# A change to a kernel

A Trainium2 kernel in Tile. Each change is traced through the code before it is run; then its result is given, and at the end why.

## The inputs

From the reference program:

~~~python
D_MODEL = 1024
BATCH = 1
SEQ = 512
DEPTH = 2
RW_HEADS = 8
RW_HEAD_DIM = 64
RW_WIDTH = RW_HEADS * RW_HEAD_DIM
RW_DECAY_RANK = 64
RW_ICLR_RANK = 64
RW_GATE_RANK = 128
RW_COLS = 3 * RW_WIDTH + RW_DECAY_RANK + RW_ICLR_RANK + RW_GATE_RANK
RW_GN_EPS = 64e-5
RET_HEADS = 4
RET_QK_DIM = 64
RET_V_DIM = 128
RET_QK_WIDTH = RET_HEADS * RET_QK_DIM
RET_V_WIDTH = RET_HEADS * RET_V_DIM
RET_COLS = 2 * RET_QK_WIDTH + 2 * RET_V_WIDTH
RET_CHUNK = 128
ROPE_BASE = 10000.0
SG_GROUPS = 4
SG_CHUNK = 128
SG_WIDTH = 512
SG_GROUP_DIM = SG_WIDTH // SG_GROUPS
SG_COLS = 2 * SG_WIDTH
N_BRANCH = 3
BRANCH_WIDTH = 512
GATE_COLS = N_BRANCH * D_MODEL
IN_COLS = RW_COLS + RET_COLS + SG_COLS + GATE_COLS
D_FF = 2816
CONV_WIDTH = 3
EPS = 1e-6
kernel_name = "hybrid_rwkv7_retention_sgu_gated_merge"
~~~

The reference program's inputs, by name, type and shape:

~~~text
x: float32 [1, 512, 1024]
norm1_g: float32 [2, 1024]
w_in: float32 [2, 1024, 7424]
rw_mu: float32 [2, 1792]
rw_w0: float32 [2, 512]
rw_w_up: float32 [2, 64, 512]
rw_a0: float32 [2, 512]
rw_a_up: float32 [2, 64, 512]
rw_g_up: float32 [2, 128, 512]
rw_k_k: float32 [2, 512]
rw_k_a: float32 [2, 512]
rw_r_k: float32 [2, 8, 64]
rw_lnx_g: float32 [2, 8, 64]
rw_lnx_b: float32 [2, 8, 64]
sg_ln_g: float32 [2, 512]
sg_ln_b: float32 [2, 512]
sg_w_s: float32 [2, 4, 128, 128]
sg_b: float32 [2, 4, 128]
w_branch: float32 [2, 3, 512, 1024]
w_out: float32 [2, 1024, 1024]
norm2_g: float32 [2, 1024]
ffn_w_up: float32 [2, 1024, 5632]
ffn_conv_w: float32 [2, 3, 5632]
ffn_conv_b: float32 [2, 5632]
ffn_w_down: float32 [2, 2816, 1024]
final_g: float32 [1024]
~~~

## The kernel

This version passes the check below. Parts that the changes do not touch are left out, as marked.

~~~python
import math
from contextlib import ExitStack
import numpy as np
import concourse.bass as bass
from concourse import mybir
F32 = mybir.dt.float32
F32R = mybir.dt.float32r
AF = mybir.ActivationFunctionType
ALU = mybir.AluOpType
AX = mybir.AxisListType
ADD, SUB, MUL, POW, MAX = ALU.add, ALU.subtract, ALU.mult, ALU.pow, ALU.max
L = 2
D = 1024
S = 512
NC = 4
# ... lines 16 to 34 stand in the diff
class Emit:
    def __init__(self, ctx, tc, a):
# ... lines 37 to 50 stand in the diff
        self.cnt += 1
        return f"{s}_{self.cnt}"
    def u(self, shape=(128, 512), dt=F32, n="u"):
        return self.up.tile(list(shape), dt, name=self.nm(n), tag="u")
    def acc(self, shape=(128, 512)):
        return self.pa.tile(list(shape), F32, name=self.nm("acc"), tag="acc")
    def sm(self, shape=(128, 512)):
        return self.ps.tile(list(shape), F32, name=self.nm("sm"), tag="sm")
    def fs(self, shape=(128, 512)):
        return self.pf.tile(list(shape), F32, name=self.nm("fs"), tag="fs")
    def small(self, shape, n="s", bufs=None):
        kw = {} if bufs is None else {"bufs": bufs}
        return self.sp.tile(list(shape), F32, name=self.nm(n), tag=n, **kw)
    def rw(self, shape, n, bufs):
        return self.rwp.tile(list(shape), F32, name=self.nm(n), tag=n, bufs=bufs)
    def r(self, shape=(128, 512), dt=F32, n="r"):
        return self.rg.tile(list(shape), dt, name=self.nm(n), tag="r")
    def wunit(self, src, n=512):
        nc = self.nc
        raw = self.wp.tile([128, 512], F32, name=self.nm("wr"), tag="wr")
        hi = self.wp.tile([128, 512], F32R, name=self.nm("wh"), tag="wh")
        lo = self.wp.tile([128, 512], F32R, name=self.nm("wl"), tag="wl")
# ... lines 73 to 77 left out
    def split(self, src, al=None):
        al = al or self.u
        hi, lo = al(dt=F32R, n="hi"), al(dt=F32R, n="lo")
        self.nc.scalar.copy(hi, src)
        self.nc.vector.tensor_tensor(lo, src, hi, op=SUB)
        return hi, lo
    def mm3(self, ps, w, x, start, stop):
        (wh, wl), (xh, xl) = w, x
        mm = self.nc.tensor.matmul
        mm(ps, wh, xl, start=start, stop=False)
        mm(ps, wh, xh, start=False, stop=False)
        mm(ps, wl, xh, start=False, stop=stop)
# ... lines 90 to 98 left out
    def colF(self, l, idx):
        ps = self.acc()
        self.matF(ps, self.a["wall"][l, idx], self.h)
        return ps
    def blkT(self, l, idx):
        nc = self.nc
        pss = [self.acc((128, 2, 256)), self.acc((128, 2, 256))]
        for q in range(4):
            wh, wl = self.wunit(self.a["wall"][l, idx + q // 2][:, (q % 2) * 512:(q % 2) * 512 + 512])
            for j in range(2):
                k = 2 * q + j
                xh, xl = self.h[k]
                ws = slice(j * 256, j * 256 + 256)
# ... lines 112 to 119 left out
    def norm_add(self, st, xj, gname=None):
        nc, V = self.nc, self.nc.vector
        j = len(st["z"])
        if gname is not None:
            z = self.u(n="z")
            V.tensor_scalar(z, xj, self.p(gname, j), None, op0=MUL)
            st["z"].append(self.split(z))
        else:
            st["z"].append(None)
        sq = self.u(n="sq")
        nc.scalar.activation(sq, xj, AF.Square)
        if st["acc"] is not None:
            V.tensor_tensor(sq, st["acc"], sq, op=ADD)
        st["acc"] = sq
    def norm_new(self):
        return {"z": [], "acc": None}
    def norm_end(self, st):
        nc, V = self.nc, self.nc.vector
        pt = self.sm((128, 4))
        for c in range(NC):
            nc.tensor.matmul(pt[:, c:c + 1], st["acc"][:, c * 128:c * 128 + 128], self.c("ones")[:, 0:1], start=True, stop=True)
        ms = self.small((128, 4), "ms")
# ... lines 142 to 152 stand in the diff
        self.h = st["z"]
    def c(self, n):
        i = list(CC).index(n)
        end = list(CC.values())[i + 1] if i + 1 < len(CC) else NCC
        return self.con[:, CC[n]:end]
    def p(self, n, j):
        return self.pc[:, PC[n] + j:PC[n] + j + 1]
    def run(self):
        nc, tc, a, V = self.nc, self.tc, self.a, self.nc.vector
        self.con = self.cp.tile([128, NCC], F32, name="con")
        self.load_pc(0)
        st = self.norm_new()
        for j in range(8):
            t = self.u(n="x")
# ... lines 167 to 172 stand in the diff
            mg = self.mixer(l)
            st = self.norm_new()
            x = self.wout(l, mg, xd, st)
            self.norm_end(st)
            act = self.ffn_up(l)
            st = self.norm_new()
            x, xd = self.ffn_down(l, act, x, st)
            self.rp.__exit__(None, None, None)
        self.norm_end(st)
        for j in range(8):
            t = self.u(n="o")
            V.scalar_tensor_tensor(t, x[j], self.p("fg", j), self.rsF, op0=MUL, op1=MUL)
            nc.sync.dma_start(a["out"][:, j, :], t)
    def load_pc(self, l):
        self.pc = self.sp.tile([128, NPC], F32, name=self.nm("pc"), tag="pc")
        self.nc.scalar.dma_start(self.pc, self.a["pcols"][l])
    def mixer(self, l):
# ... lines 190 to 219 stand in the diff
            V.tensor_tensor(p, ps, self.rsF, op=MUL)
            t = self.r(n="rwc")
            A.activation(t, p, AF.Identity, scale=omu[:, m:m + 1])
# ... lines 223 to 241 stand in the diff
            rc.append(col(m))
# ... lines 243 to 267 stand in the diff
                T.matmul(pn[:, c, :], kkn[:, c * 128:c * 128 + 128], self.c("bones2"), start=True, stop=True)
            nn = self.small((128, 4, 2), "nn")
# ... lines 270 to 304 stand in the diff
        cols3(2)
        prep(1)
        cols3(3)
        prep(2)
        gd = col(13)
# ... lines 310 to 372 stand in the diff
            V.tensor_tensor(h8(y), h8(y), s1.unsqueeze(2).to_broadcast([128, 8, 64]), op=SUB)
            sq = self.r(n="ysq")
            A.activation(sq, y, AF.Square)
            s2 = self.small((128, 8), "s2")
            V.tensor_reduce(s2, h8(sq), axis=AX.X, op=ADD)
            V.tensor_scalar(s2, s2, 1.0 / 64, 64e-5, op0=MUL, op1=ADD)
            rs = self.small((128, 8), "rs8")
            nc.gpsimd.tensor_tensor(rs, s2, self.c("mhalf")[:, 0:8], op=POW)
            V.tensor_tensor(h8(y), h8(y), rs.unsqueeze(2).to_broadcast([128, 8, 64]), op=MUL)
# ... lines 382 to 452 stand in the diff
        qkF = []
        kd = []
        for blk in range(2):
            pss = self.blkT(l, 14 + 2 * blk)
            tabC, tabS = self.u((128, 4, 128)), self.u((128, 4, 128))
            nc.scalar.dma_start(tabC, a["rot"][:, 2 * blk])
            nc.scalar.dma_start(tabS, a["rot"][:, 2 * blk + 1])
            ro = []
            for hf in range(2):
                s = self.u((128, 2, 256), n="qs")
                for e in range(2):
                    A.activation(s[:, e, :], pss[hf][:, e, :], AF.Identity, scale=rsT[:, 2 * hf + e:2 * hf + e + 1])
                src = s.rearrange("p c (h e d) -> p (c h) e d", e=2, d=32)
# ... lines 466 to 470 left out
                V.tensor_tensor(ov, src, Cc.unsqueeze(2).to_broadcast([128, 8, 2, 32]), op=MUL)
                V.tensor_tensor(b[:, :, 0, :], src[:, :, 1, :], Ss, op=MUL)
                V.tensor_tensor(b[:, :, 1, :], src[:, :, 0, :], Ss, op=MUL)
                V.tensor_tensor(ov[:, :, 0, :], ov[:, :, 0, :], b[:, :, 0, :], op=SUB)
                V.tensor_tensor(ov[:, :, 1, :], ov[:, :, 1, :], b[:, :, 1, :], op=ADD)
                ro.append(o)
                if blk == 1:
                    kk = self.u((128, 2, 256), n="kd")
# ... lines 479 to 481 left out
            fs = []
            for j in range(2):
                pt = self.fs()
# ... lines 485 to 505 left out
        for b in range(2):
            pss = self.blkT(l, 22 + 2 * b)
            row = []
            for hf in range(2):
# ... lines 510 to 512 left out
                th = self.u((128, 2, 256), n="sth")
# ... lines 514 to 519 left out
        for c in range(NC):
            cs = slice(c * 128, c * 128 + 128)
            scs = []
            for e in range(2):
                pS = self.fs((128, 2, 128))
                ks = slice(64 * e, 64 * e + 64)
# ... lines 526 to 528 left out
                V.tensor_tensor(sc, pS, self.c("rmask")[:, 256 * e:256 * e + 256].rearrange("p (h i) -> p h i", i=128), op=MUL)
                scs.append(sc)
            for e in range(2):
                pO = self.fs((128, 2, 128))
                ks = slice(64 * e, 64 * e + 64)
# ... lines 534 to 545 left out
                nc.gpsimd.tensor_tensor(rr, ss, self.c("mhalf")[:, 0:2], op=POW)
# ... lines 547 to 559 left out
                        V.scalar_tensor_tensor(Rn[:, j, :], R[:, j, :], self.c("rdec")[:, j:j + 1], pk[:, j, :], op0=MUL, op1=ADD)
# ... lines 561 to 563 left out
        for h in range(4):
            pt = self.fs()
# ... lines 566 to 568 left out
        self.yret = out
    def sgu(self, l):
        nc, V, A, T, a = self.nc, self.nc.vector, self.nc.scalar, self.nc.tensor, self.a
        vg = [self.u(n="sgv") for _ in range(NC)]
        for b in range(2):
            pss = self.blkT(l, 30 + 2 * b)
            for c in range(NC):
                A.activation(vg[c][:, b * 256:b * 256 + 256], pss[c // 2][:, c % 2, :], AF.Gelu, scale=self.rsT[:, c:c + 1])
            yield
        lg, lb = self.u(), self.u()
        nc.scalar.dma_start(lg, a["sglg"][l:l + 1, :].to_broadcast([128, 512]))
        nc.scalar.dma_start(lb, a["sglb"][l:l + 1, :].to_broadcast([128, 512]))
        for c in range(NC):
            st = self.small((128, 6), "bst")
            V.bn_stats(st, vg[c])
            mv = self.small((128, 2), "bmv")
            V.bn_aggr(mv, st)
            ve = self.small((128, 1), "bve")
            V.tensor_scalar(ve, mv[:, 1:2], 1e-6, None, op0=ADD)
            rs = self.small((128, 1), "brs")
            nc.gpsimd.tensor_tensor(rs, ve, self.c("mhalf")[:, 0:1], op=POW)
            V.tensor_scalar(vg[c], vg[c], mv[:, 0:1], rs[:, 0:1], op0=SUB, op1=MUL)
            V.tensor_tensor(vg[c], vg[c], lg, op=MUL)
            V.tensor_tensor(vg[c], vg[c], lb, op=ADD)
        bs = self.u((128, 4, 128))
# ... lines 594 to 600 stand in the diff
            ug = self.u(n="sgu")
            V.tensor_tensor(ug, pu, self.rsF, op=MUL)
            A.activation(ug, ug, AF.Gelu)
            pm = self.fs((128, 4, 128))
            for c in range(NC):
                T.matmul(pm[:, c, :], vg[c][:, g * 128:g * 128 + 128], ws[:, g, :], start=True, stop=True)
            t = self.u((128, 4, 128), n="sgm")
            V.tensor_tensor(t, pm, bs[:, g, :].unsqueeze(1).to_broadcast([128, 4, 128]), op=ADD)
            t2 = t.rearrange("p c i -> p (c i)")
            V.tensor_tensor(t2, t2, ug, op=MUL)
            out.append(self.split(t2, self.r))
            yield
        self.ysg = out
    def gate(self, l, br):
        out = []
        for m in range(8):
            pg = self.colF(l, 34 + br * 8 + m)
            t = self.u(n="gth")
            self.nc.vector.tensor_tensor(t, pg, self.rsF, op=MUL)
            self.nc.scalar.activation(t, t, AF.Tanh, scale=0.5)
            out.append(t)
        return out
    def merge(self, l, br, y, mg, th=None):
        nc, V = self.nc, self.nc.vector
        out = []
# ... lines 626 to 632 stand in the diff
                t = th[m]
            ps = self.acc()
            self.matF(ps, self.a["wall"][l, 58 + br * 4 + m // 2][:, (m % 2) * 512:(m % 2) * 512 + 512], y)
            V.scalar_tensor_tensor(t, t, 1.0, ps, op0=ADD, op1=MUL)
# ... lines 637 to 643 stand in the diff
        out = []
        for m in range(8):
            xi = self.u(n="xi")
            nc.sync.dma_start(xi, xd[m])
            ps = self.acc()
            self.matF(ps, self.a["wall"][l, 70 + m], mg)
            V.scalar_tensor_tensor(xi, ps, 0.5, xi, op0=MUL, op1=ADD)
            out.append(xi)
            self.norm_add(st, xi, "n2")
# ... lines 653 to 666 stand in the diff
            for j in (i, NFF + i):
                ps = self.acc()
                self.matF(ps, self.a["wall"][l, 78 + 2 * i + (j >= NFF)], self.h)
                u = self.u(n="fu")
                V.tensor_tensor(u, ps, self.rsF, op=MUL)
                t = self.u(n="cv")
                A.activation(t, u, AF.Identity, scale=self.p("cw2", j), bias=self.p("cb", j))
                V.scalar_tensor_tensor(t[:, 1:], u[:, :511], self.p("cw1", j), t[:, 1:], op0=MUL, op1=ADD)
                V.scalar_tensor_tensor(t[:, 2:], u[:, :510], self.p("cw0", j), t[:, 2:], op0=MUL, op1=ADD)
                cs.append(t)
            g, v = cs
            th = self.u(n="fth")
            A.activation(th, g, AF.Tanh, scale=0.5)
            V.scalar_tensor_tensor(th, th, 1.0, g, op0=ADD, op1=MUL)
            V.tensor_tensor(th, th, v, op=MUL)
            hi, lo = at(), at()
            A.copy(hi, th)
            V.tensor_tensor(lo, th, hi, op=SUB)
            act.append((hi, lo))
        return act
    def ffn_down(self, l, act, x, st):
        nc, V = self.nc, self.nc.vector
# ... lines 689 to 691 left out
        for m in range(8):
            ps = self.acc()
            self.matF(ps, self.a["wdn"][l, m], act)
            V.scalar_tensor_tensor(x[m], ps, 0.5, x[m], op0=MUL, op1=ADD)
            out.append(x[m])
            self.norm_add(st, x[m], "n1" if l < L - 1 else None)
            if l < L - 1:
                d = self.dp.tile([128, 512], F32, name=self.nm("xd"))
                nc.gpsimd.dma_start(d, x[m])
                xd.append(d)
        return out, xd
_INV_FREQ = [float.fromhex(s) for s in (
# ... lines 704 to 707 left out
    "0x1.1a71ec0000000p-7 0x1.a3b1680000000p-8 0x1.37d1120000000p-8 0x1.cf56460000000p-9 "
    "0x1.583e260000000p-9 0x1.ff85260000000p-10 0x1.7c0a780000000p-10 0x1.1a5b4a0000000p-10 "
    "0x1.a38fca0000000p-11 0x1.37b8240000000p-11 0x1.cf31380000000p-12 0x1.5822940000000p-12 "
    "0x1.ff5c2c0000000p-13 0x1.7bec160000000p-13 0x1.1a44b60000000p-13 0x1.a36e2e0000000p-14").split()]
def _constants():
    i = np.arange(128)
    con = {}
# ... lines 715 to 727 stand in the diff
    con["rmask"] = rm[:, [0, 2, 1, 3]].reshape(128, 512)
    con["kdec"] = np.exp((127.0 - i[:, None]) * lg[None]) * 0.125
    con["rdec"] = np.exp(128.0 * lg)[2 * np.arange(2)[None] + i[:, None] // 64]
    con["mhalf"] = np.full((128, 32), -0.5)
    c = np.concatenate([con[n] for n in CC], 1).astype(np.float32)
    ang = np.arange(S, dtype=np.float32)[:, None] * np.asarray(_INV_FREQ, np.float32)[None]
    cs = np.stack([np.cos(ang.astype(np.float64)), np.sin(ang.astype(np.float64))], 0)
    qd = np.exp((np.arange(S) % 128 + 1.0)[:, None] * lg[None])
    q = cs[:, :, None, :] * qd[None, :, :, None]
    k = np.repeat(cs[:, :, None, :], 4, 2)
    rot = np.concatenate([q, k], 0).reshape(4, 4, 128, 128).transpose(2, 0, 1, 3)
    return c, np.ascontiguousarray(rot).astype(np.float32)
def _chunks(w):
    K, N = w.shape
# ... lines 742 to 746 left out
def _layout(i):
    wall, wdn, pcols = [], [], []
    for l in range(L):
# ... lines 750 to 753 left out
        for j in range(2):
            parts.append(_tblock(w[:, RWC + 256 * j:RWC + 256 * j + 256]))
        for j in range(2):
            wv = w[:, RWC + 512 + 512 * j:RWC + 1024 + 512 * j].reshape(D, 4, 128)
            for e in range(2):
                parts.append(_tblock(wv[:, [e, e + 2]].reshape(D, 256)))
        parts.append(_chunks(w[:, b:b + 512]))
        for j in range(2):
            parts.append(_tblock(w[:, b + 512 + 256 * j:b + 768 + 256 * j]))
        parts.append(_chunks(w[:, gate0:]))
        for j in range(3):
            parts.append(_chunks(i["w_branch"][l, j]).reshape(4, 2, 128, 512).transpose(0, 2, 1, 3).reshape(4, 128, 1024))
        parts.append(_chunks(i["w_out"][l]))
# ... lines 767 to 773 stand in the diff
        pcols.append(np.concatenate([_cols(c[n]) for n in PC], 1))
    con, rot = _constants()
    return {
# ... lines 777 to 784 stand in the diff
    }
def kernel(**inputs):
    import concourse.bacc as _bacc
    import concourse.tile as _tile
    from concourse.bass_utils import run_bass_kernel_spmd as _run
    arrays = {n: np.ascontiguousarray(v) for n, v in _layout({n: np.asarray(v) for n, v in inputs.items()}).items()}
    nc = _bacc.Bacc("TRN2", target_bir_lowering=False, num_devices=1)
    args = {n: nc.dram_tensor(n, v.shape, F32, kind="ExternalInput").ap() for n, v in arrays.items()}
    args["out"] = nc.dram_tensor("out", (128, 8, S), F32, kind="ExternalOutput").ap()
# ... lines 794 to 797 left out
    return np.ascontiguousarray(y.transpose(1, 0, 2).reshape(D, S).T)[None]
~~~

## The check

Each version is built for the chip and then run in the instruction-level simulator with its race detector on. The run must end, and the outputs must be finite and agree with the reference within bounds. A version can fail by a data race, a semaphore race, a deadlock, NaN or inf, wrong values, a read of memory that it has not written, or a refusal by the build. The simulator fills memory that was never written with NaN and refuses most reads of bytes that still belong to an earlier tile. Tile gives a tile its slot at its first write; tiles of one tag take their slots in the order in which the code first writes them, while other ready work may be reordered; a deadlock over slots is found when the kernel is built.

## Change 1, to the kernel above

~~~diff
--- before.py
+++ after.py
@@ -16,19 +16,18 @@
 NFF = 22
 DFF = 2816
 RWC, RETC, SGC = 1792, 1536, 1024
-NU, NR, NFP = 36, 29, 18
+NU, NR, NFP = 33, 14, 39
 EXP_HALF = math.exp(-0.5)
 PC = {}
 _o = 0
-for _n, _w in (("n1", 8), ("mu", 14), ("kk", 4), ("ka", 4), ("a0", 4), ("rk", 4), ("lg", 4), ("lb", 4),
+for _n, _w in (("n1", 8), ("mu", 14), ("kk", 4), ("ka", 4), ("a0", 4), ("w0", 4), ("rk", 4), ("lg", 4), ("lb", 4),
                ("n2", 8), ("cw0", 44), ("cw1", 44), ("cw2", 44), ("cb", 44), ("fg", 8)):
     PC[_n] = _o
     _o += _w
 NPC = _o
 CC = {}
 _o = 0
-for _n, _w in (("ident", 128), ("mstr", 128), ("mmix", 384), ("tri", 128), ("trx", 128), ("bones", 128),
-               ("ones", 128), ("bones2", 2), ("rmask", 512), ("kdec", 4), ("rdec", 2), ("mhalf", 32)):
+for _n, _w in (("ident", 128), ("gmask", 128), ("le", 128), ("bones", 128), ("ones", 1), ("bones2", 2), ("rmask", 512), ("kdec", 4), ("rdec", 2), ("mhalf", 32)):
     CC[_n] = _o
     _o += _w
 NCC = _o
@@ -37,14 +36,13 @@
         self.tc, self.nc, self.a = tc, tc.nc, a
         tp = lambda n, b, **k: ctx.enter_context(tc.tile_pool(name=n, bufs=b, **k))
         self.cp = tp("cp", 1)
-        self.wp = tp("wp", 4)
+        self.wp = tp("wp", 3)
         self.up = tp("up", NU)
         self.rg = tp("rg", NR)
         self.sp = tp("sp", 2)
         self.pa = tp("pa", 3, space=bass.MemoryType.PSUM)
-        self.ps = tp("ps", 3, space=bass.MemoryType.PSUM)
+        self.ps = tp("ps", 4, space=bass.MemoryType.PSUM)
         self.pf = tp("pf", 1, space=bass.MemoryType.PSUM)
-        self.py = tp("py", 1, space=bass.MemoryType.PSUM)
         self.dp = tp("dp", 1, space=bass.MemoryType.DRAM)
         self.cnt = 0
     def nm(self, s):
@@ -142,11 +140,9 @@
         V.tensor_scalar(ms, pt, 1.0 / D, 1e-6, op0=MUL, op1=ADD)
         rs = self.small((128, 4), "rs")
         nc.gpsimd.tensor_tensor(rs, ms, self.c("mhalf")[:, 0:4], op=POW)
-        dg = self.u((128, 4, 128), n="dg")
+        pb = self.sm()
         for c in range(NC):
-            V.tensor_scalar(dg[:, c, :], self.c("ident"), rs[:, c:c + 1], None, op0=MUL)
-        pb = self.sm()
-        nc.tensor.matmul(pb, self.c("ones"), dg.rearrange("p c t -> p (c t)"), start=True, stop=True)
+            nc.tensor.transpose(pb[:, c * 128:c * 128 + 128], rs[:, c:c + 1].to_broadcast([128, 128]), self.c("ident"))
         rb = self.small((128, 512), "rsF", bufs=1)
         nc.scalar.copy(rb, pb)
         self.rsT, self.rsF = rs, rb
@@ -167,6 +163,11 @@
             nc.sync.dma_start(t, a["xT"][:, j, :])
             self.norm_add(st, t, "n1")
         nc.scalar.dma_start(self.con, a["con"])
+        self.rst = self.cp.tile([128, 512], F32, name="rst")
+        V.memset(self.rst, 1.0)
+        V.memset(self.rst[:, 0:512:64], 0.0)
+        self.bonesR = self.cp.tile([128, 128], F32R, name="bonesR")
+        nc.scalar.copy(self.bonesR, self.c("bones"))
         xd = [a["xT"][:, j, :] for j in range(8)]
         for l in range(L):
             self.norm_end(st)
@@ -190,30 +191,34 @@
         with self.tc.tile_pool(name=f"rw{l}", bufs=1) as rp:
             self.rwp = rp
             yrw = self.rwkv(l)
-            for _ in self.retention(l):
-                pass
-            for _ in self.sgu(l):
-                pass
-            mg = self.merge(l, 1, self.yret, None)
-            mg = self.merge(l, 2, self.ysg, mg)
-            th = self.gate(l, 0)
-            return self.merge(l, 0, yrw, mg, th)
+        self.rp = self.tc.tile_pool(name=f"ff{l}", bufs=NFP)
+        self.fp = self.rp.__enter__()
+        for _ in self.retention(l):
+            pass
+        for _ in self.sgu(l):
+            pass
+        mg = self.merge(l, 1, self.yret, None)
+        mg = self.merge(l, 2, self.ysg, mg)
+        th = self.gate(l, 0)
+        return self.merge(l, 0, yrw, mg, th)
+    def f(self, shape=(128, 512), dt=F32, n="a"):
+        return self.fp.tile(list(shape), dt, name=self.nm(n), tag="a")
     def rwkv(self, l):
         nc, V, A, a = self.nc, self.nc.vector, self.nc.scalar, self.a
         T = nc.tensor
-        cols = {}
+        q8 = lambda t: t.rearrange("p (c t) -> p c t", t=64)
+        pcol = lambda n, w: self.pc[:, PC[n]:PC[n] + w]
         omu = self.small((128, 14), "omu")
-        V.tensor_scalar(omu, self.pc[:, PC["mu"]:PC["mu"] + 14], -1.0, 1.0, op0=MUL, op1=ADD)
-        ha0 = self.small((128, 4), "ha0")
-        V.tensor_scalar(ha0, self.pc[:, PC["a0"]:PC["a0"] + 4], 0.5, None, op0=MUL)
+        V.tensor_scalar(omu, pcol("mu", 14), -1.0, 1.0, op0=MUL, op1=ADD)
+        haw = self.small((128, 8), "haw")
+        V.tensor_scalar(haw, pcol("a0", 8), 0.5, None, op0=MUL)
         hka = self.small((128, 4), "hka")
-        V.tensor_scalar(hka, self.pc[:, PC["ka"]:PC["ka"] + 4], 0.5, None, op0=MUL)
+        V.tensor_scalar(hka, pcol("ka", 4), 0.5, None, op0=MUL)
         oka = self.small((128, 4), "oka")
-        V.tensor_scalar(oka, self.pc[:, PC["ka"]:PC["ka"] + 4], -0.5, 1.0, op0=MUL, op1=ADD)
-        wup = self.r((65, 512))
-        nc.scalar.dma_start(wup, a["wup1"][l])
-        aup = self.r()
-        nc.scalar.dma_start(aup[64:128, :], a["aup"][l])
+        V.tensor_scalar(oka, pcol("ka", 4), -0.5, 1.0, op0=MUL, op1=ADD)
+        wua = self.u(n="wua")
+        nc.scalar.dma_start(wua, a["wua"][l])
+        Wh, Wl = self.split(wua)
         def col(m):
             ps = self.colF(l, m)
             p = self.r(n="rwp")
@@ -223,19 +228,10 @@
             V.scalar_tensor_tensor(t[:, 1:], p[:, :511], self.p("mu", m), t[:, 1:], op0=MUL, op1=ADD)
             return t
         wa = col(12)
-        tw = self.r((65, 512), n="tw")
-        V.memset(tw[64:65, :], 1.0)
-        A.activation(tw[0:64, :], wa[0:64, :], AF.Tanh)
-        ldT = []
-        for c in range(NC):
-            ps = self.sm()
-            T.matmul(ps, tw[0:65, c * 128:c * 128 + 128], wup, start=True, stop=True)
-            t = self.r(n="ld")
-            A.activation(t, ps, AF.Tanh, scale=0.5)
-            V.tensor_scalar(t, t, -0.5 * EXP_HALF, -0.5 * EXP_HALF, op0=MUL, op1=ADD)
-            ldT.append(t)
-        MT = self.rwp.tile([128, 32, 128], F32, name=self.nm("MT"))
-        At, Rt, Bt, Kt, Vf, bv, fs = [], [], [], [], [], [], []
+        A.activation(wa[0:64, :], wa[0:64, :], AF.Tanh)
+        Xh, Xl = self.split(wa)
+        G = self.rwp.tile([128, 64, 128], F32, name=self.nm("G"))
+        AR, BK, Vf, bv, fs = [], [], [], [], []
         kc, rc = [], []
         def cols3(m):
             kc.append(col(4 + m))
@@ -243,25 +239,18 @@
             Vf.append(col(8 + m))
         def prep(m):
             k, r, v = kc[m], rc[m], Vf[m]
-            psi, psx = self.sm(), self.sm()
-            for c in range(NC):
-                cs = slice(c * 128, c * 128 + 128)
-                lw = ldT[c][:, m * 128:m * 128 + 128]
-                T.matmul(psi[:, cs], lw, self.c("tri"), start=True, stop=True)
-                T.matmul(psx[:, cs], lw, self.c("trx"), start=True, stop=True)
-            Ein, Eout, Eex = self.r(n="ei"), self.r(n="eo"), self.r(n="ee")
-            A.activation(Ein, psi, AF.Exp)
-            A.activation(Eout, psi, AF.Exp, scale=-1.0)
-            A.activation(Eex, psx, AF.Exp)
-            f = self.small((128, 4), "f", bufs=10)
-            V.reciprocal(f[:, 0:3], Eex[:, 128:512:128])
-            V.tensor_tensor(f[:, 0:3], f[:, 0:3], Ein[:, 127:511:128], op=MUL)
-            fs.append(f)
-            psa = self.sm()
-            T.matmul(psa, aup[64:128, m * 128:m * 128 + 128], wa[64:128, :], start=True, stop=True)
-            tha = self.r(n="tha")
-            A.activation(tha, psa, AF.Tanh, scale=0.5, bias=ha0[:, m:m + 1])
-            kkn = self.r(n="kkn")
+            ms = slice(m * 128, m * 128 + 128)
+            pL, pA = self.sm(), self.sm()
+            for i in range(3):
+                w, x = (Wh, Wh, Wl)[i], (Xl, Xh, Xh)[i]
+                for ks, o in ((slice(64, 128), pA), (slice(0, 64), pL)):
+                    T.matmul(o, w[ks, ms], x[ks, :], start=i == 0, stop=i == 2)
+            ar = self.rw((128, 8, 2, 64), "ar", 4)
+            bk = self.rw((128, 8, 2, 64), "bk", 4)
+            t1, t2, t3 = [self.rw((128, 2, 512), "cs", 3) for _ in range(3)]
+            ld, cm = t1[:, 0, :], t1[:, 1, :]
+            ci, tha = t2[:, 0, :], t2[:, 1, :]
+            kkn = t3[:, 0, :]
             A.activation(kkn, k, AF.Square, scale=self.p("kk", m))
             pn = self.sm((128, 4, 2))
             for c in range(NC):
@@ -270,35 +259,51 @@
             V.tensor_scalar(nn, pn, 1e-24, None, op0=MAX)
             rn = self.small((128, 4, 2), "rn")
             nc.gpsimd.tensor_tensor(rn, nn, self.c("mhalf")[:, 0:8].rearrange("p (a b) -> p a b", b=2), op=POW)
+            A.activation(ld, pL, AF.Tanh, scale=0.5, bias=haw[:, 4 + m:5 + m])
+            V.tensor_scalar(ld, ld, -0.5 * EXP_HALF, -0.5 * EXP_HALF, op0=MUL, op1=ADD)
+            V.tensor_tensor_scan(ci, self.rst, ld, 0.0, op0=MUL, op1=ADD)
+            V.tensor_tensor(q8(cm), q8(ci), q8(ci)[:, :, 31:32].to_broadcast([128, 8, 64]), op=SUB)
+            V.tensor_tensor(ld, cm, ld, op=SUB)
+            Eout, Ein, Eex = ci, cm, ld
+            A.activation(Eout, cm, AF.Exp, scale=-1.0)
+            A.activation(Eex, ld, AF.Exp)
+            A.activation(Ein, cm, AF.Exp)
+            f = self.small((128, 8), "f", bufs=10)
+            V.reciprocal(f[:, 0:7], Eex[:, 64:512:64])
+            V.tensor_tensor(f[:, 0:7], f[:, 0:7], Ein[:, 63:511:64], op=MUL)
+            fs.append(f)
+            A.activation(tha, pA, AF.Tanh, scale=0.5, bias=haw[:, m:m + 1])
             pr = self.sm()
-            rb = self.small((128, 4, 2, 64), "rb", bufs=1)
-            V.tensor_copy(rb, rn.unsqueeze(3).to_broadcast([128, 4, 2, 64]))
             for c in range(NC):
-                T.matmul(pr[:, c * 128:c * 128 + 128], rb[:, c].rearrange("p a b -> p (a b)"), self.c("ident"), start=True, stop=True)
+                for hh in range(2):
+                    T.transpose(pr[64 * hh:64 * hh + 64, c * 128:c * 128 + 128], rn[:, c, hh:hh + 1].to_broadcast([128, 64]), self.c("ident"))
             V.scalar_tensor_tensor(kkn, k, self.p("kk", m), pr, op0=MUL, op1=MUL)
-            at, bt, kt, rt = Eex, kkn, Eout, Ein
-            V.scalar_tensor_tensor(at, kkn, -1.0, Eex, op0=MUL, op1=MUL)
+            V.scalar_tensor_tensor(ar[:, :, 0, :], q8(kkn), -1.0, q8(Eex), op0=MUL, op1=MUL)
             V.scalar_tensor_tensor(kkn, tha, 1.0, kkn, op0=ADD, op1=MUL)
-            V.scalar_tensor_tensor(bt, kkn, 0.5, Eout, op0=MUL, op1=MUL)
-            pms = [self.sm((128, 4, 128)) for _ in range(2)]
-            for c in range(NC):
-                cs = slice(c * 128, c * 128 + 128)
-                for hh in range(2):
-                    ks = slice(64 * hh, 64 * hh + 64)
-                    T.matmul(pms[hh][:, c, :], bt[ks, cs], at[ks, cs], start=True, stop=True)
-            for hh in range(2):
-                u0 = 2 * m + hh
-                V.tensor_tensor(MT[:, u0:32:8, :], pms[hh], self.c("mstr").unsqueeze(1).to_broadcast([128, 4, 128]), op=MUL)
+            V.scalar_tensor_tensor(bk[:, :, 0, :], q8(kkn), 0.5, q8(Eout), op0=MUL, op1=MUL)
             V.tensor_scalar(tha, tha, hka[:, m:m + 1], oka[:, m:m + 1], op0=MUL, op1=ADD)
             kp = k
             V.tensor_tensor(kp, k, tha, op=MUL)
-            V.tensor_tensor(kt, kp, Eout, op=MUL)
-            V.tensor_tensor(rt, r, Ein, op=MUL)
+            V.tensor_tensor(bk[:, :, 1, :], q8(kp), q8(Eout), op=MUL)
+            V.tensor_tensor(ar[:, :, 1, :], q8(r), q8(Ein), op=MUL)
+            for g in range(2):
+                pgs = [self.sm((128, 4, 128)) for _ in range(2)]
+                for j in range(4):
+                    c = 4 * g + j
+                    for hh in range(2):
+                        ks = slice(64 * hh, 64 * hh + 64)
+                        T.matmul(pgs[hh][:, j, :], bk[ks, c, :, :].rearrange("p a t -> p (a t)"),
+                                 ar[ks, c, :, :].rearrange("p a t -> p (a t)"), start=True, stop=True)
+                for hh in range(2):
+                    u0 = (2 * m + hh) * 8 + 4 * g
+                    V.tensor_tensor(G[:, u0:u0 + 4, :], pgs[hh], self.c("gmask").unsqueeze(1).to_broadcast([128, 4, 128]), op=MUL)
             V.scalar_tensor_tensor(kp, r, self.p("rk", m), kp, op0=MUL, op1=MUL)
+            kh, kl = self.split(kp, self.r)
             pbn = self.sm()
-            T.matmul(pbn, self.c("bones"), kp, start=True, stop=True)
+            T.matmul(pbn, self.bonesR, kl, start=True, stop=False)
+            T.matmul(pbn, self.bonesR, kh, start=False, stop=True)
             V.tensor_tensor(kp, v, pbn, op=MUL)
-            At.append(at); Rt.append(rt); Bt.append(bt); Kt.append(kt); bv.append(kp)
+            AR.append(ar); BK.append(bk); bv.append(kp)
         cols3(0)
         cols3(1)
         prep(0)
@@ -310,63 +315,58 @@
         prep(3)
         A.activation(gd, gd, AF.Tanh, scale=0.5)
         V.tensor_scalar(gd, gd, 0.5, 0.5, op0=MUL, op1=ADD)
-        self.solve(MT)
+        self.solve(G)
         St = [None] * 4
         yT = []
-        for c in range(NC):
-            cs = slice(c * 128, c * 128 + 128)
-            py = self.py.tile([128, 512], F32, name=self.nm("py"), tag="py")
-            for m in range(4):
-                cst = self.rw((128, 9, 128), "cs", 3)
-                pt = self.sm((128, 3, 128))
-                for i, src in enumerate((Bt[m], Kt[m], Vf[m])):
-                    T.transpose(pt[:, i, :], src[:, cs], self.c("ident"))
-                tt = cst[:, 0:3, :]
-                A.copy(tt, pt)
-                mats = []
-                for hh in range(2):
-                    ks = slice(64 * hh, 64 * hh + 64)
-                    pm = self.sm((128, 3, 128))
-                    T.matmul(pm[:, 0, :], Kt[m][ks, cs], At[m][ks, cs], start=True, stop=True)
-                    T.matmul(pm[:, 1, :], Kt[m][ks, cs], Rt[m][ks, cs], start=True, stop=True)
-                    T.matmul(pm[:, 2, :], Bt[m][ks, cs], Rt[m][ks, cs], start=True, stop=True)
-                    mt = cst[:, 3 + 3 * hh:6 + 3 * hh, :]
-                    V.tensor_tensor(mt, pm, self.c("mmix").rearrange("p (a b) -> p a b", b=128), op=MUL)
-                    mats.append(mt)
-                pxs = self.sm((128, 3, 128))
-                px, pu, pS = pxs[:, 0, :], pxs[:, 1, :], pxs[:, 2, :]
-                if c > 0:
-                    T.matmul(px, At[m][:, cs], St[m], start=True, stop=False, skip_group_check=True)
-                for hh in range(2):
-                    vs = slice(64 * hh, 64 * hh + 64)
-                    T.matmul(px[:, vs], mats[hh][:, 0, :], tt[:, 2, vs], start=c == 0, stop=True, skip_group_check=True)
-                X = self.rw((128, 128), "X", 3)
-                A.copy(X, px)
-                for hh in range(2):
-                    vs = slice(64 * hh, 64 * hh + 64)
-                    T.matmul(pu[:, vs], MT[:, c * 8 + 2 * m + hh, :], X[:, vs], start=True, stop=True)
-                Uu = self.rw((128, 128), "U", 3)
-                A.copy(Uu, pu)
-                ms = slice(m * 128, m * 128 + 128)
-                if c > 0:
-                    T.matmul(py[:, ms], Rt[m][:, cs], St[m], start=True, stop=False, skip_group_check=True)
-                for hh in range(2):
-                    vs = slice(64 * hh, 64 * hh + 64)
-                    o = py[:, m * 128 + 64 * hh:m * 128 + 64 * hh + 64]
-                    T.matmul(o, mats[hh][:, 1, :], tt[:, 2, vs], start=c == 0, stop=False, skip_group_check=True)
-                    T.matmul(o, mats[hh][:, 2, :], Uu[:, vs], start=False, stop=True, skip_group_check=True)
-                if c < NC - 1:
-                    T.matmul(pS, tt[:, 0, :], Uu, start=True, stop=False)
-                    T.matmul(pS, tt[:, 1, :], tt[:, 2, :], start=False, stop=True)
-                    Sn = self.rw((128, 128), "S", 6)
-                    fcol = fs[m][:, c:c + 1]
-                    V.scalar_tensor_tensor(Sn, pS, fcol, self.c("bones"), op0=MUL, op1=MUL)
-                    if c > 0:
-                        V.scalar_tensor_tensor(Sn, St[m], fcol, Sn, op0=MUL, op1=ADD)
-                    St[m] = Sn
+        for c in range(8):
+            if c % 2 == 0:
+                y = self.r(n="y")
+            yr = slice(64 * (c % 2), 64 * (c % 2) + 64)
+            for mp in range(2):
+                pt = self.sm((128, 2, 2, 128))
+                w = self.rw((128, 3, 2, 128), "cs", 3)
+                BKT, VU, X = w[:, 0], w[:, 1], w[0:64, 2]
+                for i in range(2):
+                    m = 2 * mp + i
+                    T.transpose(pt[64:128, 1, i, :], Vf[m][:, c * 64:c * 64 + 64], self.c("ident"))
+                for i in range(2):
+                    m = 2 * mp + i
+                    T.transpose(pt[:, 0, i, :], BK[m][:, c, :, :].rearrange("p a t -> p (a t)"), self.c("ident"))
+                A.copy(VU[64:128], pt[64:128, 1])
+                A.copy(BKT, pt[:, 0])
+                for i in range(2):
+                    m = 2 * mp + i
+                    P = self.sm((128, 4, 128))
+                    hv = [slice(64 * hh, 64 * hh + 64) for hh in range(2)]
+                    gu = [(2 * m + hh) * 8 + c for hh in range(2)]
+                    z = c == 0
+                    if not z:
+                        T.matmul(P[:, 0, :], AR[m][:, c, :, :].rearrange("p a t -> p (a t)"), St[m], start=True, stop=False, skip_group_check=True)
+                    for hh in range(2):
+                        T.matmul(P[0:64, 0, hv[hh]], G[64:128, gu[hh], 0:64], VU[64:128, i, hv[hh]], start=z, stop=True, skip_group_check=True)
+                    A.copy(X[:, i, :], P[0:64, 0, :])
+                    for hh in range(2):
+                        T.matmul(P[0:64, 1, hv[hh]], G[0:64, gu[hh], 0:64], X[:, i, hv[hh]], start=z, stop=True, skip_group_check=True)
+                    A.copy(VU[0:64, i, :], P[0:64, 1, :])
+                    if c < 7:
+                        for hh in range(2):
+                            T.matmul(P[hv[hh], 2, 0:64], BKT[:, i, hv[hh]], VU[:, i, hv[hh]], start=z, stop=True, skip_group_check=True)
+                        Sn = self.rw((128, 128), "S", 5)
+                        fcol = fs[m][:, c:c + 1]
+                        if z:
+                            V.memset(Sn, 0.0)
+                        else:
+                            V.tensor_scalar(Sn, St[m], fcol, None, op0=MUL)
+                        for hh in range(2):
+                            d = Sn[hv[hh], hv[hh]]
+                            V.scalar_tensor_tensor(d, P[hv[hh], 2, 0:64], fcol[hv[hh]], d, op0=MUL, op1=ADD)
+                        St[m] = Sn
+                    for hh in range(2):
+                        T.matmul(P[64:128, 0, hv[hh]], G[:, gu[hh], 64:128], VU[:, i, hv[hh]], start=z, stop=True, skip_group_check=True)
+                    A.copy(y[yr, m * 128:m * 128 + 128], P[64:128, 0, :])
+            if c % 2 == 0:
+                continue
             h8 = lambda t: t.rearrange("p (h d) -> p h d", d=64)
-            y = self.r(n="y")
-            A.copy(y, py)
             s1 = self.small((128, 8), "s1")
             V.tensor_reduce(s1, h8(y), axis=AX.X, op=ADD)
             V.tensor_scalar(s1, s1, 1.0 / 64, None, op0=MUL)
@@ -382,71 +382,55 @@
             yT.append(y)
         gup = self.r()
         nc.scalar.dma_start(gup, a["gup"][l])
+        gw, gx = self.split(gup, self.r), self.split(gd, self.r)
         out = []
         for m in range(4):
+            ms = slice(m * 128, m * 128 + 128)
             pt = self.sm()
             for c in range(NC):
-                T.transpose(pt[:, c * 128:c * 128 + 128], yT[c][:, m * 128:m * 128 + 128], self.c("ident"))
+                T.transpose(pt[:, c * 128:c * 128 + 128], yT[c][:, ms], self.c("ident"))
             t = self.r(n="yF")
             A.activation(t, pt, AF.Identity, scale=self.p("lg", m), bias=self.p("lb", m))
             V.tensor_tensor(t, t, bv[m], op=ADD)
             pg = self.sm()
-            T.matmul(pg, gup[:, m * 128:m * 128 + 128], gd, start=True, stop=True)
+            self.mm3(pg, (gw[0][:, ms], gw[1][:, ms]), gx, True, True)
             V.tensor_tensor(t, t, pg, op=MUL)
             out.append(self.split(t, self.r))
         return out
-    def solve(self, MT):
-        nc, V, A, T = self.nc, self.nc.vector, self.nc.scalar, self.nc.tensor
-        rp = self.rwp
+    def solve(self, G):
+        V, A, T = self.nc.vector, self.nc.scalar, self.nc.tensor
+        flat = lambda t: t.rearrange("p t s -> p (t s)")
         NS = self.rw((128, 32, 32), "cs", 3)
         TS = self.rw((128, 32, 32), "cs", 3)
-        TMP = rp.tile([128, 256], F32, name=self.nm("TMP"))
+        TMP = self.rwp.tile([128, 256], F32, name=self.nm("TMP"))
         V.memset(TS, 0.0)
-        V.memset(TS.rearrange("p t s -> p (t s)")[:, 0:1024:33], 1.0)
-        for b in range(4):
-            P = slice(32 * b, 32 * b + 32)
-            V.transpose(NS[P, :, :], MT[P, :, 32 * b:32 * b + 32].rearrange("p u t -> p t u"))
+        V.memset(flat(TS)[:, 0:1024:33], 1.0)
+        grp = [(b, h, slice(64 * b + 32 * h, 64 * b + 32 * h + 32)) for b in range(2) for h in range(2)]
+        blk = lambda b, h: G[32 * b:32 * b + 32, 32 * h:32 * h + 32, 32 * b:32 * b + 32].rearrange("p u t -> p t u")
+        for b, h, P in grp:
+            V.transpose(NS[P, :, :], blk(b, h))
         for k in range(31):
             r, c = 31 - k, k + 1
             tmp = TMP[:, :r * c].rearrange("p (r c) -> p r c", c=c)
             V.tensor_tensor(tmp, NS[:, k + 1:, k:k + 1].to_broadcast([128, r, c]),
                             TS[:, k:k + 1, :c].to_broadcast([128, r, c]), op=MUL)
             V.tensor_tensor(TS[:, k + 1:, :c], TS[:, k + 1:, :c], tmp, op=ADD)
-        for b in range(4):
-            P = slice(32 * b, 32 * b + 32)
-            V.transpose(MT[P, :, 32 * b:32 * b + 32].rearrange("p u t -> p t u"), TS[P, :, :])
-        TD = self.rw((128, 32, 32), "cs", 3)
-        V.transpose(TD.rearrange("p u s -> p s u"), TS.rearrange("p t s -> p s t"))
+        TD = [NS[0:32], self.rw((128, 32, 32), "cs", 3)[0:32]]
+        for h in range(2):
+            V.transpose(TD[h].rearrange("p u s -> p s u"), TS[32 * h:32 * h + 32].rearrange("p t s -> p s t"))
+        for b, h, P in grp:
+            V.transpose(blk(b, h), TS[P, :, :])
         for g in range(4):
-            us = range(8 * g, 8 * g + 8)
-            gs = slice(8 * g, 8 * g + 8)
-            z = self.sm((128, 8, 32))
+            us = range(16 * g, 16 * g + 16)
+            z = self.sm((128, 16, 32))
             for i, u in enumerate(us):
-                for q in (0, 64):
-                    T.matmul(z[q + 32:q + 64, i, :], MT[q:q + 32, u, q + 32:q + 64], TD[q:q + 32, u, :], start=True, stop=True)
-            zs = self.r((128, 8, 32), n="zs")
-            for q in (0, 64):
-                A.copy(zs[q + 32:q + 64], z[q + 32:q + 64])
-            pt = self.sm((128, 8, 32))
+                T.matmul(z[32:64, i, :], G[0:32, u, 32:64], TD[u // 32][:, u % 32, :], start=True, stop=True)
+            zs = self.r((128, 16, 32), n="zs")
+            A.copy(zs[32:64], z[32:64])
+            pt = self.sm((128, 16, 32))
             for i, u in enumerate(us):
-                for q in (0, 64):
-                    T.matmul(pt[q:q + 32, i, :], zs[q + 32:q + 64, i, :], MT[q + 32:q + 64, u, q + 32:q + 64], start=True, stop=True)
-            for q in (0, 64):
-                A.copy(MT[q:q + 32, gs, q + 32:q + 64], pt[q:q + 32])
-            pa = self.sm((64, 8, 64))
-            for i, u in enumerate(us):
-                T.transpose(pa[:, i, :], MT[0:64, u, 0:64], self.c("ident")[0:64, 0:64])
-            Aa = self.r((64, 8, 64), n="Aa")
-            A.copy(Aa, pa)
-            z = self.sm((128, 8, 64))
-            for i, u in enumerate(us):
-                T.matmul(z[64:128, i, :], MT[0:64, u, 64:128], Aa[:, i, :], start=True, stop=True)
-            Z = self.r((128, 8, 64), n="Z")
-            A.copy(Z[64:128], z[64:128])
-            pt = self.sm((64, 8, 64))
-            for i, u in enumerate(us):
-                T.matmul(pt[:, i, :], Z[64:128, i, :], MT[64:128, u, 64:128], start=True, stop=True)
-            A.copy(MT[0:64, gs, 64:128], pt)
+                T.matmul(pt[0:32, i, :], zs[32:64, i, :], G[32:64, u, 32:64], start=True, stop=True)
+            A.copy(G[0:32, 16 * g:16 * g + 16, 32:64], pt[0:32])
     def retention(self, l):
         nc, V, A, T, a = self.nc, self.nc.vector, self.nc.scalar, self.nc.tensor, self.a
         ident, rsT = self.c("ident"), self.rsT
@@ -594,7 +578,7 @@
         nc.scalar.dma_start(bs.rearrange("p g i -> p (g i)"), a["sgb"][l:l + 1, :].to_broadcast([128, 512]))
         ws = self.u((128, 4, 128))
         nc.scalar.dma_start(ws, a["sgw"][l])
-        V.tensor_tensor(ws, ws, self.c("mmix")[:, 128:256].unsqueeze(1).to_broadcast([128, 4, 128]), op=MUL)
+        V.tensor_tensor(ws, ws, self.c("le").unsqueeze(1).to_broadcast([128, 4, 128]), op=MUL)
         out = []
         for g in range(4):
             pu = self.colF(l, 26 + g)
@@ -626,7 +610,7 @@
         for m in range(8):
             if th is None:
                 pg = self.colF(l, 34 + br * 8 + m)
-                t = self.r(n="gth")
+                t = self.f(n="gth")
                 V.tensor_tensor(t, pg, self.rsF, op=MUL)
                 nc.scalar.activation(t, t, AF.Tanh, scale=0.5)
             else:
@@ -637,7 +621,7 @@
             if mg is not None:
                 V.tensor_tensor(mg[m], mg[m], t, op=ADD)
                 t = mg[m]
-            out.append(t if th is None else self.split(t, self.r))
+            out.append(t if th is None else self.split(t, self.f))
         return out
     def wout(self, l, mg, xd, st):
         nc, V = self.nc, self.nc.vector
@@ -653,14 +637,10 @@
         return out
     def ffn_up(self, l):
         nc, V, A = self.nc, self.nc.vector, self.nc.scalar
-        self.rp = self.tc.tile_pool(name=f"ff{l}", bufs=NFP)
-        fp = self.rp.__enter__()
         nt = [0]
         def at():
             nt[0] += 1
-            if nt[0] <= NFP:
-                return fp.tile([128, 512], F32R, name=self.nm("ah"), tag="a")
-            return self.r(dt=F32R, n="ah")
+            return (self.f if nt[0] <= NFP else self.r)(dt=F32R, n="ah")
         act = []
         for i in range(NFF):
             cs = []
@@ -715,13 +695,10 @@
     con["ident"] = np.eye(128)
     lt = (i[:, None] < i[None, :]).astype(np.float64)
     le = (i[:, None] <= i[None, :]).astype(np.float64)
-    con["mstr"] = lt
-    con["mmix"] = np.concatenate([lt, le, le], 1)
-    mid = (i[:, None] <= 63) * np.ones((128, 128))
-    con["tri"] = le - mid
-    con["trx"] = lt - mid
+    con["le"] = le
+    con["gmask"] = np.tile(np.concatenate([lt[:64, :64], le[:64, :64]], 1), (2, 1))
     con["bones"] = ((i[:, None] // 64) == (i[None, :] // 64)).astype(np.float64)
-    con["ones"] = np.ones((128, 128))
+    con["ones"] = np.ones((128, 1))
     con["bones2"] = ((i[:, None] // 64) == np.arange(2)[None]).astype(np.float64)
     lg = np.log(1.0 - 2.0 ** (-5.0 - np.arange(4))).astype(np.float32).astype(np.float64)
     rm = le[:, None, :] * np.exp(-(i[:, None, None] + 1.0) * lg[None, :, None]) * 0.125
@@ -767,7 +744,7 @@
         parts.append(_chunks(i["ffn_w_up"][l]).reshape(2, NFF, 128, 1024).transpose(1, 0, 2, 3).reshape(2 * NFF, 128, 1024))
         wall.append(np.concatenate(parts, 0))
         wdn.append(_chunks(i["ffn_w_down"][l]))
-        c = {"n1": i["norm1_g"][l], "mu": i["rw_mu"][l], "kk": i["rw_k_k"][l], "ka": i["rw_k_a"][l], "a0": i["rw_a0"][l],
+        c = {"n1": i["norm1_g"][l], "mu": i["rw_mu"][l], "kk": i["rw_k_k"][l], "ka": i["rw_k_a"][l], "a0": i["rw_a0"][l], "w0": i["rw_w0"][l],
              "rk": i["rw_r_k"][l], "lg": i["rw_lnx_g"][l], "lb": i["rw_lnx_b"][l], "n2": i["norm2_g"][l],
              "cw0": i["ffn_conv_w"][l, 0], "cw1": i["ffn_conv_w"][l, 1], "cw2": i["ffn_conv_w"][l, 2],
              "cb": i["ffn_conv_b"][l], "fg": i["final_g"]}
@@ -777,8 +754,7 @@
         "xT": i["x"][0].T.reshape(8, 128, S).transpose(1, 0, 2),
         "con": con, "rot": rot,
         "wall": np.stack(wall), "wdn": np.stack(wdn), "pcols": np.stack(pcols),
-        "wup1": np.concatenate([i["rw_w_up"], i["rw_w0"][:, None, :]], 1),
-        "aup": i["rw_a_up"], "gup": i["rw_g_up"],
+        "wua": np.concatenate([i["rw_w_up"], i["rw_a_up"]], 1), "gup": i["rw_g_up"],
         "sglg": i["sg_ln_g"], "sglb": i["sg_ln_b"],
         "sgb": i["sg_b"].reshape(L, 512),
         "sgw": i["sg_w_s"].transpose(0, 3, 1, 2),
~~~

### Trace

1. The hunks, in order.
 - Constants: `NU, NR, NFP = 33, 14, 39`; `w0` joins `PC`; `CC` loses mstr, mmix, tri, trx and gains gmask, le; ones narrows to 1 column.
 - Pools: wp 4→3, ps 3→4 banks, py removed.
 - norm_end: broadcast transposes into `pb` (tag sm). run: `rst` and `bonesR` in cp.
 - mixer: the ff pool opens once the rw pool closes; new `f()` (tag "a").
 - rwkv: `wua`, 64-long chunks, `G`, tags ar, bk, cs, S. solve: 32-wide blocks over 64 units.
 - sgu: mask `le`. merge: `gth` and the final split move from `self.r` to `self.f`. ffn_up: `at()` uses f, then r.
 - Host side: `w0` in pcols, `wua` replaces wup1 and aup.

2. PSUM: pa 3 + ps 4 + pf 1 = 8 banks, against 3+3+1+1 before. The Trainium skill gives 8 banks of 2 KiB, so it fits.

3. SBUF. New: u 66 KiB, r 28, wp 3·3·2 = 18, the larger of rw (G 32, ar 16, bk 16, cs 12, S 2.5, TMP 1 = 79.5) and ff (78), con 1065·4 = 4260 B, rst 2 KiB, bonesR 0.5. That is 194 KiB + 4260 B = 202,916 B. Old: u 72, r 58, wp 24, rw 36.5 (ff 36), `rb` 2, con 1704·4 = 6816 B, which is 192.5 KiB + 6816 B = 203,936 B. The small tiles grow by a few hundred bytes (`f` 10·16 B, pc 2·16 B, `haw`). The new total is no larger than the passing one.

4. New names. `bonesR` is copied from `con` after its DMA, and `rst` is memset before any scan. `haw` scales a0 and w0, which are adjacent in `PC`, so `haw[:, 4 + m:5 + m]` is w0. `con["le"]` and `con["gmask"]` exist; norm_end reads only column 0 of ones. All are written first.

5. Does `solve` index its units correctly? `u0 = (2 * m + hh) * 8 + 4 * g` ends at 60..63, giving 64 units. For b=0, h=1, P is 32:64 and blk is `G[0:32, 32:64, 0:32]`. NS[u,t,s] = G[s,u,t]. TD[0] reuses `NS[0:32]` after the k loop, an ordering Tile tracks on the same tile. `z` takes N21·T11 at partitions 32:64 and `pt` gives T21 transposed at 0:32. Four passes of 16 cover all units, and `(128, 16, 32)` is exactly 2 KiB.

6. Accumulation in the chunk loop. At c=0, z is True and every matmul stands alone, so clearing bits loses nothing. At c=1, the `P[:, 0, :]` matmul with start=True clears the whole bank and sets bits on columns 0:128. The k·a products then add on partitions 0:64. `P[0:64, 1]` and `P[hv, 2, 0:64]` find clear bits and overwrite. `P[64:128, 0]` with start=z=False adds to r·S. No other start falls between them, and c=7 merely skips the state. This agrees with the Trainium skill's page on PSUM, under which a matmul without first_mm adds where the bit is set and overwrites where it is clear.

7. Tag "cs" has 3 slots: prep takes 3, solve takes NS, TS and TD, and the loop takes one per `mp`. Tag ar holds 4 and bk holds 4. S holds four live states plus one being written, 5 in all.

8. Tag "r" with 14 slots, inside rwkv. prep(3): three finished pairs (bv, Vf) 6, m=3's k, r, v 3, gd 1, kh and kl 2 = 12. Loop: gd 1, bv 4, Vf 4, y up to 4 = 13, and `ysq` makes 14 at most. It fits.

9. Output loop, m=1, at `self.split(t, self.r)`: bv[2], bv[3], four y, gw 2, gx 2, out[0] 2, t, hi = 14, and lo is the fifteenth. Does this lock? The PE can run ahead: pt2, pg2, pt3, pg3 fit the 4 sm slots, which are empty by then. Those transposes are the last reads of the y tiles, so four r slots come free and lo proceeds.

10. After rwkv, `yrw` is four (hi, lo) pairs from `out.append(self.split(t, self.r))`, 8 r tiles. Their only reader is `return self.merge(l, 0, yrw, mg, th)`, so they live through retention, sgu and two merges.

11. sgu still ends each group with `out.append(self.split(t2, self.r))`; its hunk alters only the mask. Groups 0, 1, 2 take 6 slots: 8 + 6 = 14, all full. Group 3 asks for hi and lo, the 15th and 16th. The old NR of 29 held 16 easily. Whether retention also places its result in r is not printed; that could only add to the count.

12. Can reordering free a slot, as in step 9? The ysg pairs are freed by `merge(l, 2, self.ysg, mg)`, whose matF contracts over all four groups for each m; even m=0 cannot finish without ysg[3], and the last read of ysg[0] is at m=7. The yrw pairs are freed only by merge 0. Its `ps` tiles share tag acc (3 slots, first written in code order) behind merge 2's, which never complete. Hence no ready instruction can release an r slot: group 3's split waits on merge 2 or merge 0, and both wait on group 3.

13. `self.f` does not relieve this: merge moved its `gth` and final split there, but `self.r` still allocates `self.rg.tile(... tag="r")` and `self.rg` has `NR` = 14.

14. Weighing: the arithmetic, masks, PSUM bits and space close. The slot cycle on "r" in layer 0's sgu holds on every schedule and is met at build time, before any simulated value. The forecast is a deadlock over slots.

Verdict before the run: it deadlocks (chance of passing: 6 in 100).

### Result

The version deadlocked.

~~~text
DeadlockException: Deadlock detected!
Tile hi_706_3734 (needed by I-3736, InstTensorCopy from kernel.py::79) is waiting for a slot of tag 'r' of pool 'rg' (bufs=14); all of that tag's slots are held by hi_395_2091, hi_400_2108, hi_405_2125, hi_410_2142, hi_670_3578, hi_682_3630, hi_694_3682, lo_396_2092, lo_401_2109, lo_406_2126, lo_411_2143, lo_671_3579, lo_683_3631, lo_695_3683.
Tile wh_842_4403 (needed by I-4406, InstTensorCopy from kernel.py::73) is waiting for a slot of tag 'wh' of pool 'wp' (bufs=3); all of that tag's slots are held by wh_814_4260, wh_826_4321, wh_838_4382.
Tile wr_853_4463 (needed by I-4466, InstDMACopy from kernel.py::72) is waiting for a slot of tag 'wr' of pool 'wp' (bufs=3); all of that tag's slots are held by wr_841_4402, wr_844_4420, wr_849_4442.
If the tiles on a line above must be live at the same time, raise bufs= for their tag or give some of them another tag.
  line 770, in kernel: with _tile.TileContext(nc) as tc, ExitStack() as ctx:
~~~

## Trying a fix

Step 11 found this fault, with steps 10 and 12. The 14 holders are four yrw pairs, hi_395 to lo_411, and three ysg pairs, hi_670 to lo_695; hi_706 is group 3's first tile. The lines on wh_842 and wr_853 are later weight loads stalled behind it.

~~~diff
--- before.py
+++ after.py
@@ -593,5 +593,5 @@
             t2 = t.rearrange("p c i -> p (c i)")
             V.tensor_tensor(t2, t2, ug, op=MUL)
-            out.append(self.split(t2, self.r))
+            out.append(self.split(t2, self.f))
             yield
         self.ysg = out
~~~

The pool behind self.f is open before sgu and has 39 slots. With eight ysg tiles it holds about 24 in merge 2, and merge 0 needs at most 24 once ysg is read out. Tag r keeps only the eight yrw tiles there. No pool grows, so the space total stands. ffn_up still gets its 39 slots after wout. What remains is a second fault in layer 1 or wrong values, which the deadlock hid; neither shows in the printed lines. Chance of passing: 80 in 100.

The patched version was refused by the build.

~~~text
DOES NOT COMPILE: (Matmult: I-547)Source Kernel "kernel:"File "kernel.py",line 279 [INTERNAL_ERROR] [NCC_IBIR151] PSUM partition on transpose matrix multiplication outputs must be 0, got partition 64 instead!
[cut]
~~~

### A second try, on top of the first

The first try's fault is gone: the slots are assigned and the build gets past them to a fault that the deadlock hid. The verifier refuses Matmult I-547 at line 279 with NCC_IBIR151: the output of a transpose must start at PSUM partition 0, and here it is 64; the message is cut inside its stack frames. In prep the change wrote T.transpose into pr[64 * hh:64 * hh + 64, ...], which starts at 64 for hh = 1. The chunk loop has the same slip in pt[64:128, 1, i, :]. The printed transposes into pb, pt[:, 0, i, :] and the pt of the output loop start at 0. This repair keeps these destinations; VU[64:128] is copied from partitions 64:128. An ordinary matmul against ident gives the same values and may write there, as the z[32:64] and P[64:128] products do.

~~~diff
--- before.py
+++ after.py
@@ -277,5 +277,5 @@
             for c in range(NC):
                 for hh in range(2):
-                    T.transpose(pr[64 * hh:64 * hh + 64, c * 128:c * 128 + 128], rn[:, c, hh:hh + 1].to_broadcast([128, 64]), self.c("ident"))
+                    T.matmul(pr[64 * hh:64 * hh + 64, c * 128:c * 128 + 128], rn[:, c, hh:hh + 1].to_broadcast([128, 64]), self.c("ident"), start=True, stop=True)
             V.scalar_tensor_tensor(kkn, k, self.p("kk", m), pr, op0=MUL, op1=MUL)
             V.scalar_tensor_tensor(ar[:, :, 0, :], q8(kkn), -1.0, q8(Eex), op0=MUL, op1=MUL)
@@ -329,5 +329,5 @@
                 for i in range(2):
                     m = 2 * mp + i
-                    T.transpose(pt[64:128, 1, i, :], Vf[m][:, c * 64:c * 64 + 64], self.c("ident"))
+                    T.matmul(pt[64:128, 1, i, :], Vf[m][:, c * 64:c * 64 + 64], self.c("ident"), start=True, stop=True)
                 for i in range(2):
                     m = 2 * mp + i
~~~

Each product of a [128, 64] operand with ident is the [64, 128] transpose, and the partition rule for transposes no longer applies. No tile is added. Every write in pr and pt stands alone, so start=True clears no bit that a later sum needs. The risks are the broadcast stationary operand in pr, rounding in the product for V, and another refusal or wrong values that this refusal hid; the printed arithmetic recounts well. Chance of passing: 77 in 100.

The patched version passed the check.

The pass bears out the slot count and the partition rule. It does not show that `pt[64:128, 1, i, :]` would have been refused alone. The first forecast says of a hidden fault "neither shows in the printed lines", but the refused `T.transpose(pr[...` is printed. Nor was it one of the two kinds named there, a second fault in layer 1 or wrong values: it was a refusal by the build, met in layer 0. The patch cures both faults, giving up two of the change's transposes and, during sgu, eight `ff` slots; it was not run on a chip.

## Why change 1 failed

Tiles that are live together need as many slots as there are tiles; the deadlock message gives that rule. Before the change `NR` = 29 protected these lines.

The second fault has its own rule, from the refusal: a float32 transpose on TensorE, as here, must write its output from PSUM partition 0. An ordinary float32 matmul may start at partition 64, as other printed products that the build accepts do. The starting kernel kept to the rule at both places: `pr` was filled by a matmul against `ident`, and the chunk loop's transposes wrote `pt[:, i, :]` from partition 0.

On a chip. The build stops while the instructions are being ordered, so no program exists and nothing reaches a chip.

The trace in hindsight. The forecast was right about the deadlock, and steps 10 to 12 decided it. The result also settles step 9: the output loop did get through, since `hi_410` and `lo_411` hold slots. Step 11's open point on retention closes too. That none of the 14 holders is its does not settle it alone, since merge 1 could have run ahead and freed its tiles; but four more pairs beside `yrw`, all live until merge 1, would have needed 16 slots and stopped the build before sgu's groups held any. Step 12's claim that matF contracts over all four groups rested on left-out lines, though the message agrees with it.

Step 14 weighed arithmetic, masks, PSUM bits and space, but the trace never asked at which partition a transpose may write; the build refused that once the deadlock was gone. The patched version's pass agrees with steps 3, 5 and 6 on space, `solve` and accumulation, though it tests none of them alone.

To carry over. When a change shrinks a pool and moves only some of its users to another tag, recount the tiles still in it that stay live until a later reader, across function boundaries; here outputs kept for the merges needed 16 of 14 slots. When it adds or moves a transpose on TensorE, check that the output starts at PSUM partition 0.
